# A change to a kernel

A Trainium2 kernel in raw Bass. Each change is traced through the code before it is run; then its result is given, and at the end why.

## The inputs

From the reference program:

~~~python
D_MODEL = 1024
BATCH = 1
SEQ = 1024
DEPTH = 1
HEAD_DIM = 64
POOL_WINDOWS = (2, 4, 8, 16)
POOL_GROUP = 64
POOL_WIDTH = POOL_GROUP * len(POOL_WINDOWS)
ATTN_CONFIGS = ((128, 1), (512, 4), (2048, 16))
HEADS_PER_GROUP = 4
N_ATTN_HEADS = HEADS_PER_GROUP * len(ATTN_CONFIGS)
ATTN_WIDTH = N_ATTN_HEADS * HEAD_DIM
MIX_WIDTH = POOL_WIDTH + ATTN_WIDTH
IN_PROJ_WIDTH = POOL_WIDTH + 3 * ATTN_WIDTH
ATTN_BLOCK = 64
PEER_HEADS = 8
PEER_N_KEYS = 128
PEER_N_EXPERTS = PEER_N_KEYS * PEER_N_KEYS
PEER_HALF = 128
PEER_QUERY_DIM = 2 * PEER_HALF
PEER_TOPK = 16
PEER_CHUNK = 128
RMS_EPS = 1e-6
NEG_INF = -1e30
kernel_name = "hybrid_pool_dilated_alibi_peer_block"
_drawn_inputs = setup_inputs
def setup_inputs(seed: int = 0) -> dict:
    key = jax.random.key(seed)
    ks = jax.random.split(key, 12)
    f32 = jnp.float32
    x = jax.random.normal(ks[0], (BATCH, SEQ, D_MODEL), f32)
    g_mix = 1.0 + 0.02 * jax.random.normal(ks[1], (DEPTH, D_MODEL), f32)
    w_in = jax.random.normal(ks[2], (DEPTH, D_MODEL, IN_PROJ_WIDTH), f32) * D_MODEL ** -0.5
    w_pool = jax.random.normal(ks[3], (DEPTH, len(POOL_WINDOWS), POOL_GROUP, POOL_GROUP), f32) * POOL_GROUP ** -0.5
    pool_scale = 1.0 + 0.02 * jax.random.normal(ks[4], (DEPTH, POOL_WIDTH), f32)
    w_out = jax.random.normal(ks[5], (DEPTH, MIX_WIDTH, D_MODEL), f32) * MIX_WIDTH ** -0.5
    g_ffn = 1.0 + 0.02 * jax.random.normal(ks[6], (DEPTH, D_MODEL), f32)
    w_peer_q = jax.random.normal(ks[7], (DEPTH, D_MODEL, PEER_HEADS * PEER_QUERY_DIM), f32) * D_MODEL ** -0.5
    peer_subkeys = jax.random.normal(ks[8], (DEPTH, PEER_HEADS, 2, PEER_N_KEYS, PEER_HALF), f32) * PEER_HALF ** -0.5
    peer_u = jax.random.normal(ks[9], (DEPTH, PEER_N_EXPERTS, D_MODEL), f32) * D_MODEL ** -0.5
    peer_v = jax.random.normal(ks[10], (DEPTH, PEER_N_EXPERTS, D_MODEL), f32) * PEER_HEADS ** -0.5
    g_final = 1.0 + 0.02 * jax.random.normal(ks[11], (D_MODEL,), f32)
    return {"x": x, "g_mix": g_mix, "w_in": w_in, "w_pool": w_pool, "pool_scale": pool_scale,
            "w_out": w_out, "g_ffn": g_ffn, "w_peer_q": w_peer_q, "peer_subkeys": peer_subkeys,
            "peer_u": peer_u, "peer_v": peer_v, "g_final": g_final}
def setup_inputs(seed=0):
    import zlib
    import numpy as np
    out = dict(_drawn_inputs(seed))
    spreads = {}
    factors = {'g_mix': 3.025, 'pool_scale': 9.841, 'g_final': 7.991, 'g_ffn': 8.0}
    for name, (base, spread) in spreads.items():
        noise = np.random.default_rng([zlib.crc32(name.encode()), seed]).standard_normal(out[name].shape)
        drawn = base * np.exp(spread * noise) if base else spread * noise
        out[name] = __import__('jax').numpy.asarray(drawn.astype(out[name].dtype))
    for name, factor in factors.items():
        out[name] = (out[name] * factor).astype(out[name].dtype)
    return out
~~~

## The kernel

This version passes the check below. Parts that the changes do not touch are left out, as marked.

~~~python
import concourse.bass as bass
from concourse import mybir
from contextlib import ExitStack
F32 = mybir.dt.float32
F32R = mybir.dt.float32r
U32 = mybir.dt.uint32
BF16 = mybir.dt.bfloat16
F16 = mybir.dt.float16
ALU = mybir.AluOpType
ACT = mybir.ActivationFunctionType
AX = mybir.AxisListType
P = 128
D = 1024
S = 1024
KC = D // P
NT = S // P
HALF = 512
DH = 64
GROUPS = 3
# ... lines 20 to 111 left out
def rows_added(n):
    g, u = divmod(n, UNITS_G)
    by_group = [ROWS_UNIT0, *[ROWS_UNIT] * (NG - 2), ROWS_UNIT_LAST]
    return sum(sum(rows) for rows in by_group[:g]) + (sum(by_group[g][:u]) if u else 0)
# ... lines 116 to 133 left out
QT = S // 4
# ... lines 135 to 159 left out
def build(nc, x, g_mix, w_in, w_pool, pool_scale, w_out, g_ffn, w_q, subkeys, u, u_rows, v, g_final,
          ident_c, iota_c, bias01_c, bias2_c, sel_c, edge_c, inv_c, out):
    ctx = ExitStack()
    with ctx:
# ... lines 164 to 185 left out
        wpool = at("wpool", 127.125, [P, 2, DH])
# ... lines 187 to 195 left out
        vt = [at(f"vt{s}", 154 + 28 * s, [P, 12, 4 * DH]) for s in range(2)]
# ... lines 197 to 203 left out
        lt = at("lt", 104, [P, 2, GROUPS, QT])
        mn = at("mn", 110, [P, 2, QT])
        sel = at("sel", 128, [P, 4, 2, P])
# ... lines 207 to 252 left out
        bank = [ctx.enter_context(nc.psum_tensor(f"bank{k}", [P, HALF], F32)) for k in range(6)]
# ... lines 254 to 274 left out
        xn_done = sem("xn_done")
# ... lines 276 to 293 left out
        al_st = sem("al_st")
        al_e = sem("al_e")
        bc_done = sem("bc_done")
        bc_mul = sem("bc_mul")
# ... lines 298 to 396 left out
        AL_LESS, AL_ALL = 5, 14
        BC_BANKS = (3, 4, 5, 2)
        BC_AHEAD = 6
        def score_bank(n):
            return 0 if n >= (GROUPS - 1) * UNITS and n % 2 else 4
        def stat_place(kind, g):
            return (2 + kind, g * QT) if g < GROUPS - 1 else (4 + kind, 0)
# ... lines 404 to 427 left out
        def _(sp):
# ... lines 429 to 449 left out
            for n in range(OUT_PIECES):
                load_piece(W_OUT0 + n, wout_d[n])
                if n == 1:
                    sp.wait_ge(s_done, 2 * 2 * UNITS)
                    sp.dma_start(sel[:, :, :, :], sel_c).then_inc(sel_in, 16)
# ... lines 455 to 469 left out
            def store_item(t):
                if query_of(t) is None:
                    sp.wait_ge(act_done, 2 * t + 2)
                    sp.dma_start(act_d[chunk_of(t)], act_st[:, t % 2, :]).then_inc(act_out[t % 2], 16)
            load_item(0)
            load_item(1)
            for t in range(2 * BODY1):
                load_item(t + 2)
                if t:
                    store_item(t - 1)
            with sp.Fori(BODY1, B0) as it:
                for s in range(2):
                    sp.wait_ge(lo_done, it * 2 + (W_U0 + s + 1))
                    sp.dma_start(w_raw[:, s, :], u_d[it * 2 + (2 + s - Q_PIECES)]).then_inc(raw_in[s], 16)
                    sp.wait_ge(act_done, it * 4 + 2 * s)
                    sp.dma_start(act_d[it * 2 + (s - 1 - Q_PIECES)], act_st[:, 1 - s, :]).then_inc(act_out[1 - s], 16)
            def store_strip(st):
                sp.wait_ge(gs_done, 8 * st + 8)
                sp.dma_start(g_d[st], g_st[:, st % 2, :, :]).then_inc(g_out[st % 2], 16)
            for t in range(2 * B0, 2 * C0):
                load_item(t + 2)
                store_item(t - 1)
                if t % 2 == 0 and t > 2 * B0:
                    store_strip(t // 2 - B0 - 1)
                if t == 2 * C0 - 4:
                    sp.wait_ge(xp_done, NGT)
                    for k in range(EARLY_TILES):
                        sp.dma_start(yg[k][:, :], x1_d[DT + k]).then_inc(ye_in, 16)
            def load_v(j):
                if j >= VR:
                    sp.wait_ge(vl_done, j - VR + 1)
                sp.dma_start(v_raw[:, j % VR, :], v[j, :, :]).then_inc(v_in[j % VR], 16)
            for it in range(C0, ITEM_BODIES):
                for t in (2 * it, 2 * it + 1):
                    if t + 2 < ITEMS:
                        load_item(t + 2)
                    store_item(t - 1)
                    if t == 2 * C0:
                        store_strip(STRIPS - 1)
            load_v(VR)
            store_item(ITEMS - 1)
            load_v(VR + 1)
            for s in range(2):
                sp.wait_ge(act_out[s], 16 * stores_before(ITEMS + s))
            sp.wait_ge(m1_done, 2 * ITEMS)
            sp.wait_ge(row_used, ROW_ITEMS)
            for k in range(EARLY_TILES, NGT):
                sp.dma_start(yg[k][:, :], x1_d[DT + k]).then_inc(yd_in, 16)
            for i in (FIRST, KEPT):
                sp.dma_start(y[i][:, :], x1_d[i]).then_inc(y_in, 16)
            load_a(sp, AR)
            for g in range(NG):
                for u in range(UNITS_G):
                    n = UNITS_G * g + u
                    if n + AR + 1 < N_UNITS:
                        load_a(sp, n + AR + 1)
                    if g and u < 2:
                        load_g(sp, g, 1, u + 2)
                    elif g + 1 < NG and u == 3:
                        load_first(sp, g + 1)
                    elif g + 1 < NG and 4 <= u < 8:
                        load_g(sp, g + 1, 0, u - 4)
                    elif g + 1 < NG and u >= 8:
                        load_g(sp, g + 1, 1, u - 8)
            sp.wait_ge(vl_done, NK)
            sp.wait_ge(pd_done, unit_of(NG - 1, VJ - 1) + 1)
            for i in range(KEPT):
                sp.dma_start(y[i][:, :], x1_d[i]).then_inc(yk_in, 16)
            sp.dma_start(gain2[:, :], bcast_row(g_final)).then_inc(gain_in, 16)
            for n, i in enumerate(FINAL[:-1]):
                sp.wait_ge(yo_done, n + 1)
                sp.dma_start(out_t[i], yo[:, n % 4, :]).then_inc(y_out[n % 4], 16)
            for c in range(2):
                cols = slice(c * HALF, (c + 1) * HALF)
                sp.wait_ge(yo_done, NT + c)
                sp.dma_start(out_t[FINAL[-1]][:, cols], yo[:, 3, cols]).then_inc(y_out[3], 16)
            for k in range(4):
                sp.wait_ge(y_out[k], 16 * (NT // 4 + (k == 3)))
        @block.gpsimd
        def _(pool):
# ... lines 550 to 555 stand in the diff
                lower(W_OUT0 + n, wo[n][:, 1, :], wo[n][:, 0, :])
            for n in range(Q_PIECES):
                lower(W_Q0 + n, w_lo[:, n % 2, :], w_hi[:, n % 2, :])
            def lower_u(it, s, parts=1):
                pool.wait_ge(hi_done, it * 2 + (W_U0 + s + 1))
                for k in range(parts):
                    cols = slice(k * D // parts, (k + 1) * D // parts)
                    ins = nc.gpsimd.tensor_tensor(w_lo[:, s % 2, cols], w_raw[:, s % 2, cols], w_hi[:, s % 2, cols],
                                                  ALU.subtract)
                ins.then_inc(lo_done, 1)
            def gather_u(k):
                if k >= RING:
                    pool.wait_ge(row_used, k - RING + 1)
                r, e = row_item(k)
                if e is None:
                    if r % P == 0:
                        pool.wait_ge(ids_done, r // P + 1)
                    nc.gpsimd.indirect_dma_start(u_row[k % RING][:, :], None, u_rows,
                                                 bass.IndirectOffsetOnAxis(ids[:, r:r + 1], 0)
                                                 ).then_inc(row_in[k % RING], 16)
                else:
                    c = e % EARLY_TILES * P + e // EARLY_TILES
                    nc.gpsimd.indirect_dma_start(u_row[k % RING][:, :], None, v_rows,
                                                 bass.IndirectOffsetOnAxis(ids[:, c:c + 1], 0)
                                                 ).then_inc(row_in[k % RING], 16)
            asked = [0]
            def gathers_u(upto):
                while asked[0] < min(upto, ROW_ITEMS):
                    gather_u(asked[0])
                    asked[0] += 1
            def rows_by(t):
                if t < GATHER_ITEM + len(FIRST_ASKS):
                    return FIRST_ASKS[t - GATHER_ITEM]
                if t < 2 * BODY1:
                    hp, part = divmod(t - Q_ITEM0 - 2, 2)
                    return (2 * ROWS_EARLY + sum(QUERY_ROWS[:hp]) + part * QUERY_ROWS[hp] // 2
                            + (3 if hp < 3 else 5))
                m = t - 2 * BODY1
                behind = ASKED_LESS[m] if m < len(ASKED_LESS) else 0
                return ROWS_Q + (ROWS_FRONT - ROWS_Q) * (t - 2 * BODY1) // (2 * B0 - 2 * BODY1) + 5 - behind
            for t in range(2 * B0):
                lower_u(0, t, 2)
                if t == GATHER_ITEM:
                    pool.wait_ge(x1_first, 16)
                    pool.wait_ge(x1_out, 16 * (NT - 1))
                    pool.wait_ge(xp_done, 1)
                if t >= GATHER_ITEM:
                    gathers_u(rows_by(t))
            for n in range(4 * PAIRS):
                if n:
                    pool.wait_ge(gj_done, 4 * n + 1)
                lower_u(B0 + n // 2, n % 2)
                gathers_u(ROWS_FRONT + RING + ROW_AT[n + 1])
            for n in range(2 * (ITEM_BODIES - C0)):
                lower_u(C0 + n // 2, n % 2)
                gathers_u(ROWS_C + RING - 2 + (n + 1) * ROWS_BODY_C // 2)
            gathers_u(ROW_ITEMS)
            def gather_d(k):
                if k >= DR:
                    pool.wait_ge(yd_done, k - DR + 1)
                elif k >= 2:
                    pool.wait_ge(row_used, last_item(ROW_PLACES[k - 2]) + 1)
                t, c = late_row(k)
                c += t * P
                nc.gpsimd.indirect_dma_start(d_row[k % DR][:, :], None, v_rows,
                                             bass.IndirectOffsetOnAxis(ids[:, c:c + 1], 0)).then_inc(d_in[k % DR], 16)
            for k in range(2):
                pool.wait_ge(g_out[k], 16 * PAIRS)
            for k in range(LATE_ROWS):
                gather_d(k)
        @block.scalar
        def _(act):
            def upper(n, dst):
                act.wait_ge(raw_in[n % 2], 16 * (n // 2 + 1))
                nc.scalar.activation(dst, w_raw[:, n % 2, :], ACT.Copy).then_inc(hi_done, 1)
            def upper_slot(n, m):
                if m >= 2:
                    act.wait_ge(pj_done, PIECE_BANKS[m - 2])
                upper(n, w_hi[:, n % 2, :])
            def norm_stats(k, i):
# ... lines 636 to 711 left out
            def projections(g):
# ... lines 713 to 717 left out
                for q in range(4):
                    n = 2 + 6 * g + q
                    dst = (qt if q < 2 else kt)[g % 2][:, q % 2, :].rearrange("p (r l) -> p r l", r=n_res)
                    for hf in range(2):
                        take(dst[:, :, hf * length // 2:(hf + 1) * length // 2],
                             lambda b: b[:, :].rearrange("p (l r) -> p r l", r=n_res),
                             -DH ** -0.5 if q < 2 else 1.0)
# ... lines 725 to 736 left out
                for j, (_, rows) in enumerate(turned_tiles(g)):
                    take(vt[g % 2][0:rows, j, :], lambda b: b[0:rows, 0:4 * DH])
# ... lines 739 to 751 left out
            for k in range(UNITS):
                exps(GROUPS - 1, k)
                if k in (2, 3, 5, 6):
                    n = (2, 3, 5, 6).index(k)
                    act.wait_ge(pool_ev, 4)
                    cols = slice(n % 2 * HALF, (n % 2 + 1) * HALF)
# ... lines 758 to 765 left out
            act.wait_ge(al_st, AL_LESS)
            nc.scalar.activation(lt[:, 0, :, :], lt[:, 0, :, :], ACT.Exp).then_inc(al_e, 1)
            for n in range(WO_EARLY + 2, OUT_PIECES - 1):
                upper(W_OUT0 + n, wo[n][:, 0, :])
            for n in range(4 * GROUPS):
                if n == 4:
                    upper(W_OUT0 + OUT_PIECES - 1, wo[OUT_PIECES - 1][:, 0, :])
                act.wait_ge(bc_mul, n + 1)
                cols = slice(n % 2 * HALF, (n % 2 + 1) * HALF)
                nc.scalar.activation(h_hi[:, 2 + n // 2, cols], ot[:, n // 2, cols], ACT.Copy).then_inc(mx_hi, 1)
            act.wait_ge(bc_done, 4 * GROUPS)
# ... lines 777 to 796 left out
            def take_item(t):
# ... lines 798 to 805 left out
                for hf in range(2):
                    cols = slice(hf * MH, (hf + 1) * MH)
# ... lines 808 to 864 left out
            early = slice(0, EARLY_TILES * P)
# ... lines 866 to 901 left out
            rest = slice(EARLY_TILES * P, ROWS)
# ... lines 903 to 956 left out
            for c in range(2):
                cols = slice(c * HALF, (c + 1) * HALF)
# ... lines 959 to 963 left out
        def _(dve):
# ... lines 965 to 982 left out
            def norm_lower(k, i):
                for c in range(2):
# ... lines 985 to 987 left out
                    cols = slice(tile * P, (tile + 1) * P)
# ... lines 989 to 994 left out
            for i in range(NT):
# ... lines 996 to 998 left out
                norm_apply(0, i, xs[:, i, :], normed(0, i)[:, :], xn_done)
# ... lines 1000 to 1048 left out
            def probs_out(g, k):
# ... lines 1050 to 1054 left out
                for j, (_, rows) in enumerate(tiles):
                    src = bank[6][0:rows, :].rearrange("p (e j q) -> p e j q", e=2, j=2)[:, :, j, :]
                    dst = pt[0:rows, n % 2, :, :].rearrange("p (e j) q -> p e j q", e=2)[:, :, j, :]
# ... lines 1058 to 1069 left out
            def quarter(kind, g):
                b, c0 = stat_place(kind, g)
                return bank[b][:, c0:c0 + QT].rearrange("p (r s) -> p s r", r=NRES[g])
# ... lines 1073 to 1075 left out
            for n in range(GROUPS * UNITS + 2):
# ... lines 1077 to 1087 left out
                if 0 <= m < 4:
                    cols = slice(m % 2 * HALF, (m % 2 + 1) * HALF)
# ... lines 1090 to 1095 left out
            for g in range(1, GROUPS):
                dve.wait_ge(st_done, 2 if g < last else 5)
                step(V.tensor_tensor(natural(mn[:, 0, :], g), natural(mn[:, 0, :], g), quarter(0, g), ALU.min),
                     al_st, al)
            for g in range(GROUPS):
                step(V.tensor_tensor(natural(lt[:, 0, g, :], g), natural(mn[:, 0, :], g), quarter(0, g),
                                     ALU.subtract), al_st, al)
# ... lines 1103 to 1105 left out
            for g in range(GROUPS):
                dst = quarter(1, g) if g else natural(mn[:, 1, :], g)
                step(V.tensor_tensor(dst, quarter(1, g), natural(lt[:, 0, g, :], g), ALU.mult), al_st, al)
            for g in range(1, GROUPS):
                step(V.tensor_tensor(natural(mn[:, 1, :], g), natural(mn[:, 1, :], g), quarter(1, g), ALU.add),
                     al_st, al)
            whole = bank[BC_BANKS[-1]][:, 0:QT]
            step(V.reciprocal(whole, mn[:, 1, :]), al_st, al)
            for g in range(GROUPS):
                step(V.tensor_tensor(lt[:, 0, g, :], lt[:, 0, g, :], whole, ALU.mult), al_st, al)
            assert al[0] == AL_ALL
            dve.wait_ge(ot_ev, GROUPS * UNITS)
            def mixed_low(n):
                cols = slice(n % 2 * HALF, (n % 2 + 1) * HALF)
# ... lines 1120 to 1122 left out
            for n in range(4 * GROUPS):
                cols = slice(n % 2 * HALF, (n % 2 + 1) * HALF)
                dve.wait_ge(bc_done, n + 1)
                V.tensor_tensor(ot[:, n // 2, cols], ot[:, n // 2, cols], bank[BC_BANKS[n % 4]][:, :],
                                ALU.mult).then_inc(bc_mul, 1)
# ... lines 1128 to 1132 left out
            for n, i in enumerate(ORDER):
# ... lines 1134 to 1136 left out
                for hf in range(2):
                    m = 2 * n + hf
                    dve.wait_ge(op_done, m + 1)
                    cols = slice(hf * HALF, (hf + 1) * HALF)
                    V.tensor_tensor(xs[:, i, cols], bank[(m + 2) % 4 if n else 6 + hf][:, :], xs[:, i, cols],
                                    ALU.add).then_inc(x1_done, 1)
                norm_scale(1, n, xs[:, i, :], normed(1, n), xn_done)
# ... lines 1144 to 1209 left out
            def dots(rows):
                for r in range(rows):
                    dot_row()
            def best_pairs(t, rows=(0, 0, 0)):
# ... lines 1214 to 1222 left out
                dots(rows[0])
                group([V.match_replace(rest_c[:, h, :], top2[:, h, 0:8], cand[:, h, :], -FAR) for h in range(PH)])
                group([V.max(top2[:, h, 8:16], rest_c[:, h, :]) for h in range(PH)])
                dots(rows[1])
# ... lines 1227 to 1230 left out
                dots(rows[2])
            def pair_keys(t, rows=(0, 0, 0, 0)):
# ... lines 1233 to 1244 left out
                for half, test, keys in ((0, ALU.is_ge, delta[:, :, :]), (1, ALU.is_equal, key_b[:, :, :])):
                    dots(rows[2 * half])
# ... lines 1247 to 1250 left out
                    dots(rows[2 * half + 1])
# ... lines 1252 to 1255 left out
            for t in range(NGT):
                best_pairs(DT + t)
                pair_keys(DT + t)
                cols = slice(t * P, (t + 1) * P)
# ... lines 1260 to 1289 left out
            def gate_words(hf):
                cols = slice(hf * TT[0] * P, hf * TT[0] * P + half_width(hf))
# ... lines 1292 to 1347 left out
            def add_first(g):
                dve.wait_ge(first_done, 2 * g + 2)
                for c in range(2):
                    cols = slice(c * HALF, (c + 1) * HALF)
# ... lines 1352 to 1355 left out
            def add_turn(g):
                dve.wait_ge(turn_done, g + 1)
                for c in range(2):
                    cols = slice(c * HALF, (c + 1) * HALF)
# ... lines 1360 to 1362 left out
            def add_kept(q, columns=range(2)):
                for c in columns:
                    dve.wait_ge(kept_done, q + 1 + (c if q == LAST else 0))
                    cols = slice(c * HALF, (c + 1) * HALF)
# ... lines 1367 to 1452 left out
            for c in range(2):
                cols = slice(c * HALF, (c + 1) * HALF)
# ... lines 1455 to 1457 left out
        def _(pe):
            def both_halves(lhs_hi, lhs_lo, banks, done, n=HALF, between=None, freed=None):
                for k in range(KC):
                    part = slice(k * P, (k + 1) * P)
# ... lines 1462 to 1472 left out
            def norm_turn(k, i):
                n0 = k * NT + i
                pe.wait_ge(xn_done, n0 + 1)
# ... lines 1476 to 1485 left out
            def first_pieces(c, hf, k0, k1):
                for k in range(k0, k1):
                    part = slice(k * P, (k + 1) * P)
# ... lines 1489 to 1515 left out
            def project_half(n, h, half):
# ... lines 1517 to 1520 left out
                for k in range(half * KC // 2, (half + 1) * KC // 2):
                    part = slice(k * P, (k + 1) * P)
# ... lines 1523 to 1546 left out
            def turn_v(g, j):
                first, rows = turned_tiles(g)[j]
                b = pj[0]
                early = g == 0 and first + rows <= HALF
                pe.wait_ge(pj_free, max(PJ_VT[g] - 2 * early, b - 3))
                for c in range(2):
                    ins = pe.transpose(bank[b % 4][0:rows, c * P:(c + 1) * P], v_turned(g, c)[:, first:first + rows],
# ... lines 1554 to 1565 left out
            def qk(g, k):
# ... lines 1567 to 1573 left out
                for e in range(2):
                    rows = slice(DH * e, DH * e + DH)
                    ins = pe.matmul(bank[score_bank(n) + e][:, 0:w], qt[g % 2][rows, c, b * P:(b + 1) * P],
                                    kt[g % 2][rows, c, k0:k0 + w], start=True, stop=True)
                ins.then_inc(qk_done, 1)
            def turn(g, k):
# ... lines 1580 to 1584 left out
                for e in range(2):
                    for j, (_, rows) in enumerate(tiles):
                        c0 = lo if j == 0 else P
                        ins = pe.transpose(bank[6][0:rows, (2 * e + j) * P:(2 * e + j + 1) * P],
                                           pr[:, n % 2, e, c0:c0 + rows], ident[:, :])
                ins.then_inc(pt_done, 1)
            def pv(g, k):
                n = g * UNITS + k
                c = k // NT
                pe.wait_ge(pt_ev, n + 1)
                if n:
                    pe.wait_ge(ot_ev, n)
                tiles = window(g, k % NT)[3]
                for e in range(2):
                    for j, (tile, rows) in enumerate(tiles):
                        ins = pe.matmul(bank[7][DH * e:DH * e + DH, 0:P],
                                        vt[g % 2][0:rows, tile, (2 * c + e) * DH:(2 * c + e + 1) * DH],
                                        pt[0:rows, n % 2, 2 * e + j, :], start=(j == 0), stop=(j == len(tiles) - 1))
                ins.then_inc(pv_done, 1)
            for k in range(4):
                project(2 + k)
            pe.wait_ge(cst_in, 16 * 5)
            pool_steps = (8, 18)
            for c in range(2):
                pe.wait_ge(pool_st, pool_steps[c])
                for hf in range(2):
                    if c:
                        pe.wait_ge(pool_ev, hf + 1)
                    for a in (0, DH):
                        ins = pe.matmul(bank[6 + hf][a:a + DH, :], wpool[a:a + DH, c, :],
                                        pa[a:a + DH, c, 8 + hf * HALF:8 + (hf + 1) * HALF], start=True, stop=True)
                    ins.then_inc(pool_mm, 1)
            projection_steps(0, 16, HALVES + len(turned_tiles(0)))
            pe.wait_ge(pool_ev, 4)
            def turn_stats(kind, g):
                per, steps = S // NRES[g], S // NRES[g] // 4
                runs = min(P, steps)
                nq = max(min(P, per) // runs, 1)
                b_, c0 = stat_place(kind, g)
                pick = ident[:, :].rearrange("p (r q l) -> p q r l", q=nq, l=runs)
                for b in range(NT):
                    t0 = b * P % per
                    for q in range(nq):
                        Q = t0 // steps + q
                        c = c0 + b * P // per * steps + t0 % steps
                        ins = pe.matmul(bank[b_][32 * Q:32 * Q + 32, c:c + P // nq],
                                        stats[:, kind, g, 4 * b:4 * b + 32], pick[:, q],
                                        start=True, stop=True)
                ins.then_inc(st_done, 1)
            pe.wait_ge(pj_free, PJ_G[0])
            qk(0, 0)
            asked = 1
            projection_steps(1, 0, steps_by(1, -1))
            for n in range(GROUPS * UNITS):
                g, k = n // UNITS, n % UNITS
                turn(g, k)
                while asked < min(n + (3 if n + 1 >= (GROUPS - 1) * UNITS else 2), GROUPS * UNITS):
                    if asked % UNITS == 0:
                        pe.wait_ge(pj_free, PJ_G[asked // UNITS])
                    qk(asked // UNITS, asked % UNITS)
                    asked += 1
                if n:
                    pv((n - 1) // UNITS, (n - 1) % UNITS)
                if g + 1 < GROUPS:
                    projection_steps(g + 1, steps_by(g + 1, k - 1) if k or g == 0 else 0, steps_by(g + 1, k))
                m = n - (GROUPS - 1) * UNITS - 2
                if 0 <= m < 8 and m % 2 == 0:
                    if m == 0:
                        pe.wait_ge(stat_pad, 1)
                    turn_stats(m // 4, m // 2 % 2)
            pv(GROUPS - 1, UNITS - 1)
            for kind in range(2):
                if kind == 0:
                    pe.wait_ge(s_done, 2 * GROUPS * UNITS)
                turn_stats(kind, GROUPS - 1)
            def out_block(i, k):
                toks = slice(ORDER[i] * P, (ORDER[i] + 1) * P)
                for lhs, rhs in ((h_hi, 0), (h_hi, 1), (h_lo, 0)):
                    for h in range(2):
                        ins = pe.matmul(bank[(2 * i + 2 + h) % 4 if i else 6 + h][:, :], lhs[:, k, toks],
                                        wo[k][:, rhs, h * HALF:(h + 1) * HALF],
                                        start=(k == 0 and rhs == 0 and lhs is h_hi),
                                        stop=(k == KC - 1 and lhs is h_lo))
                        if k == KC - 1 and lhs is h_lo:
                            ins.then_inc(op_done, 1)
            pe.wait_ge(ot_ev, GROUPS * UNITS)
            for i in range(2):
                for k in range(2):
                    if i == 0:
# ... lines 1674 to 1697 stand in the diff
                    pe.wait_ge(x1_done, 2 * i - 2)
                for k in range(2 if i == 1 else 0, KC):
                    out_block(i, k)
                    if i == 2 and k == 1:
                        norm_turn(1, 0)
                    if i == NT - 1 and k == KC - 3:
                        norm_turn(1, i - 1)
                if 1 < i < NT - 1:
                    norm_turn(1, i - 1)
            def project_gathered(hp):
                n, b = W_Q0 + hp, pj[0]
                pe.wait_ge(lo_done, n + 1)
                pe.wait_ge(pj_free, b - 3)
                for k in range(KC):
                    part = slice(k * P, (k + 1) * P)
                    for lhs, rhs in ((w_hi, h_hi), (w_hi, h_lo), (w_lo, h_hi)):
                        ins = pe.matmul(bank[b % 4][:, 0:ROWS], lhs[:, n % 2, part], rhs[:, k, DS:S],
                                        start=(k == 0 and lhs is w_hi and rhs is h_hi),
                                        stop=(k == KC - 1 and lhs is w_lo))
                ins.then_inc(pj_done, 1)
                pj[0] = b + 1
            def key_scores(n, hp, b, m0, m):
                for t in range(m0, m0 + m):
                    ins = pe.matmul(b[:, (t - m0) * NK:(t - m0 + 1) * NK], q2[:, hp % 2, t * P:(t + 1) * P],
                                    sk[:, hp, :], start=True, stop=True)
                ins.then_inc(sc_done, 1)
            def gathered_scores(hp):
                pe.wait_ge(pj_free, PJ_IN + hp + 1)
                if hp >= 4:
                    pe.wait_ge(sc_free, hp - 3)
                key_scores(hp, hp, bank[4 + hp % 4], 0, NGT)
            pe.wait_ge(hl_done, LO_BANKS + 2 * (NT - 1))
            pe.wait_ge(x1_done, 2 * NT)
            project_gathered(0)
            norm_turn(1, NT - 1)
            project_gathered(1)
            pe.wait_ge(hl_done, 2 * LO_BANKS)
            pe.wait_ge(sk_in, 16)
            for hp in range(2, Q_PIECES):
                gathered_scores(hp - 2)
                project_gathered(hp)
            for hp in (Q_PIECES - 2, Q_PIECES - 1):
                gathered_scores(hp)
            def chunk(it, s, first, between=None, freed=None):
                pe.wait_ge(lo_done, it * 2 + (W_U0 + s + 1))
                if first:
                    pe.wait_ge(pj_free, PJ_ALL)
                else:
                    pe.wait_ge(act_done, it * 4 + (2 * s - 2))
                s %= 2
                both_halves(w_hi[:, s, :], w_lo[:, s, :], [bank[2 * s], bank[2 * s + 1]], m1_done, MH, between,
                            freed)
            for t in range(2 * BODY1):
                chunk(0, t, t < 2)
                hp = query_of(t - 1)
                if hp is not None:
                    pe.wait_ge(act_done, 2 * t)
                    if hp == 0:
                        pe.wait_ge(ids_done, NGT)
                    for q in range(2):
                        pe.wait_ge(sc_free, Q_PIECES + 2 * (hp - 1) + q + 1 if hp else Q_PIECES)
                        key_scores(Q_PIECES + 2 * hp + q, hp, bank[4 + q], TT[0] * q, TT[q])
            with pe.Fori(BODY1, B0 - 1) as it:
                for s in range(2):
                    chunk(it, s, False)
            def turn_route(table):
                if table == 0:
                    pe.wait_ge(route_done, 1)
                for n in (2 * table, 2 * table + 1):
                    if n >= 2:
                        pe.wait_ge(rt_ev, n - 1)
                    for q in range(TT[n % 2]):
                        ins = pe.transpose(bank[4 + n % 2][:, q * P:(q + 1) * P],
                                           route[:, table, TT[0] * (n % 2) + q, :], ident[:, :])
                    ins.then_inc(rt_done, 1)
            def turn_in(s):
                def between(k):
                    if (s, k) in TURN_AT:
                        turn_route(TURN_AT.index((s, k)))
                return between
# ... lines 1778 to 1865 left out
def kernel(x, g_mix, w_in, w_pool, pool_scale, w_out, g_ffn, w_peer_q, peer_subkeys, peer_u, peer_v, g_final):
# ... lines 1867 to 1883 left out
    ins = {
# ... lines 1885 to 1887 left out
        "w_pool": arr(np.asarray(w_pool)[0].reshape(2, 2 * DH, DH).transpose(1, 0, 2)),
# ... lines 1889 to 1906 left out
    sel = np.zeros((P, 4, 2, P), np.float32)
    for h in range(4):
        for quarter in range(4):
            sel[32 * quarter + h, quarter, h // 2, DH * (h % 2):DH * (h % 2) + DH] = 1.0
# ... lines 1911 to 1913 left out
    for g, w in enumerate((2, 4, 8, 16)):
        rows = slice(DH * (g % 2), DH * (g % 2) + DH)
        n = np.clip(t + w // 2, 0, S) - np.clip(t - w // 2, 0, S)
        edge[rows, g // 2, :] = (1.0 / n).astype(np.float32)
        inv[rows, g // 2] = 1.0 / w
    ins |= {"ident_c": np.eye(P, dtype=np.float32),
            "iota_c": np.ascontiguousarray(np.broadcast_to(np.arange(P, dtype=np.float32), (P, P))),
            "bias01_c": arr(bias01), "bias2_c": arr(bias2), "sel_c": sel, "edge_c": edge, "inv_c": inv}
# ... lines 1922 to 1928 left out
~~~

## The check

Each version is built for the chip and then run in the instruction-level simulator with its race detector on. The run must end, and the outputs must be finite and agree with the reference within bounds. A version can fail by a data race, a semaphore race, a deadlock, NaN or inf, wrong values, a read of memory that it has not written, or a refusal by the build. The simulator fills memory that was never written with NaN and refuses most reads of bytes that still belong to an earlier tile.

## Change 1, to the kernel above

~~~diff
--- before.py
+++ after.py
@@ -550,6 +550,7 @@
             def lower(n, dst, hi):
                 pool.wait_ge(hi_done, n + 1)
                 nc.gpsimd.tensor_tensor(dst, w_raw[:, n % 2, :], hi, ALU.subtract).then_inc(lo_done, 1)
+            pool.wait_ge(xn_done, NT // 2)
             for n in range(IN_PIECES):
                 lower(n, w_lo[:, n % 2, :], w_hi[:, n % 2, :])
             for n in range(OUT_PIECES):
@@ -1674,24 +1675,27 @@
                         pe.wait_ge(mx_lo, 2 * k + 2)
                         pe.wait_ge(lo_done, W_OUT0 + k + 1)
                     out_block(i, k)
-            def spread(n):
+            def spread_pair(n):
                 g, c = n // 4, n // 2 % 2
-                pe.wait_ge(al_st, AL_ALL - GROUPS + 1 if n < 3 else AL_ALL)
+                pe.wait_ge(al_st, AL_ALL - GROUPS + 1 if n == 0 else AL_ALL)
                 if n >= 4:
-                    pe.wait_ge(bc_mul, n - 3)
+                    pe.wait_ge(bc_mul, n - 2)
                 for q in range(2):
-                    ins = pe.matmul(bank[BC_BANKS[n % 4]][:, q * QT:(q + 1) * QT], sel[:, 2 * (n % 2) + q, c, :],
-                                    lt[:, 0, g, :], start=True, stop=True)
-                ins.then_inc(bc_done, 1)
+                    for k in range(2):
+                        rows = slice(DH * k, DH * k + DH)
+                        ins = pe.matmul(bank[BC_BANKS[(n + k) % 4]][:, q * QT:(q + 1) * QT],
+                                        sel[rows, 2 * k + q, c, :], lt[rows, 0, g, :], start=True, stop=True)
+                        if q:
+                            ins.then_inc(bc_done, 1)
             pe.wait_ge(sel_in, 16)
-            for n in range(BC_AHEAD):
-                spread(n)
+            for n in range(0, BC_AHEAD, 2):
+                spread_pair(n)
             for k in range(2, KC):
                 pe.wait_ge(mx_lo, 2 * k + 2)
                 pe.wait_ge(lo_done, W_OUT0 + k + 1)
                 out_block(0, k)
-                for n in range(BC_AHEAD + 2 * (k - 2), min(BC_AHEAD + 2 * (k - 1), 4 * GROUPS)):
-                    spread(n)
+                if BC_AHEAD + 2 * (k - 2) < 4 * GROUPS:
+                    spread_pair(BC_AHEAD + 2 * (k - 2))
             pe.wait_ge(bc_mul, 4 * GROUPS)
             for i in range(1, NT):
                 if i >= 2:
~~~

### Trace

1. The diff, hunk by hunk.
   - Pool stream: one added line, `pool.wait_ge(xn_done, NT // 2)`, before the first `lower`. It touches semaphore `xn_done` (value 4) and delays `lo_done`, `w_lo` and the `w_raw` slots.
   - PE stream: `spread(n)` becomes `spread_pair(n)`. It touches `al_st`, `bc_mul`, `bc_done`, banks 3, 4, 5, 2, and the operands `sel` and `lt`, now cut to 64 rows.
   - PE callers: `range(0, BC_AHEAD, 2)`, and one conditional pair per `k` in place of two singles.

2. Piece indices and operands. Even n gives n and n+1 the same `g, c = n // 4, n // 2 % 2`: n=0 gives g=0, c=0; n=6 gives 1, 1; n=10 gives 2, 1. The old piece n+k read `sel[:, 2 * (n % 2) + q, c, :]`, which is index 2k+q. The new one reads `sel[rows, 2 * k + q, c, :]`, the same index.

3. Does cutting the contraction to 64 rows lose terms? The host fills `sel[32 * quarter + h, quarter, h // 2, ...] = 1.0` for h in 0..3, and the rest stays zero. Quarter 0 is nonzero on rows 0..3, quarter 1 on 32..35, quarter 2 on 64..67, quarter 3 on 96..99. For k=0, rows 0:64 cover quarters 0 and 1. For k=1, rows 64:128 cover quarters 2 and 3. The rows dropped only contributed products with zero, so the values are kept. `lt[rows, 0, g, :]` takes the same rows as `sel`, so the partitions match. The operands are [64,128] and [64,256], starting at partition 0 or 64, which are legal row-tile starts. The output is 128 partitions by QT=256 fp32, half a bank.

4. Do two row tiles meet in one bank? The Trainium skill's PSUM page warns that TensorE writes from different row tiles of one tiling mode into one bank and quadrant at the same time raise a collision. The new order is q=0 k=0, q=0 k=1, q=1 k=0, q=1 k=1. For n=0 the banks are 3, 4, 3, 4; for n=2 they are 5, 2, 5, 2; for n=4 they are 3, 4, 3, 4 again. Since n is even, `(n + k) % 4` has the parity of k. Rows 0:64 therefore only write banks 3 and 5, and rows 64:128 only write banks 4 and 2. No bank of the pair sequence is shared between the tiles. The neighbouring `out_block(0, k)` writes banks 6 and 7. `out_block` for i=1 uses banks (2+2+h)%4, banks 0 and 1, and i=2 uses banks 2 and 3, both after `pe.wait_ge(bc_mul, 4 * GROUPS)`. That closes the collision question among the pairs and against `out_block`.

5. Accumulation flags. Both q writes have `start=True, stop=True` in one bank, at columns 0:256 and 256:512. The second start clears written-bits but not data, and nothing accumulates afterwards in these columns. The data of q=0 survives.

6. Does `bc_done` rise too early? The increment is inside the k loop under `if q`. After q=1 k=0 it is n+1, and after q=1 k=1 it is n+2. DVE piece n waits `bc_done >= n + 1` and reads `bank[BC_BANKS[n % 4]]`. At value 1, bank 3 has both halves: q=0 k=0 and q=1 k=0 are issued at or before the increment. At that time PE may be writing bank 4, while DVE reads bank 3. At value 2, bank 4 is whole. The tensor-engine page states that matmuls, row-tiled ones included, complete in program order, so the increment covers the earlier halves. The total is six pairs times 2 = 12, matching ACT's `act.wait_ge(bc_done, 4 * GROUPS)`.

7. Is a bank overwritten before DVE has read it? Pair n writes the banks of pieces n-4 and n-3. Piece n-3 is multiplied when `bc_mul` is n-2, and the wait is `bc_mul, n - 2`. n=4 waits 2 (pieces 0, 1; banks 3, 4). n=6 waits 4 (pieces 2, 3; banks 5, 2). n=10 waits 8. Each is exact.

8. The `al_st` threshold. AL_ALL is 14 and GROUPS is 3, so n=0 waits 12 and all others wait 14. The last three DVE steps are the `lt` products with `whole`, numbered 12, 13, 14. Pair 0 reads `lt` group 0, final at step 12. `whole` lies in bank 2 and is read through step 14; can PE touch bank 2 earlier? Only pair 2 reaches bank 2, with k=1, and it waits 14 by the `else AL_ALL` arm. Pair 0 writes banks 3 and 4. Bank 3 held `quarter(1, 0)` and `quarter(1, 1)`, bank 4 `quarter(0, 2)`; their last readers are the minimum, difference, product and sum steps, all before the reciprocal at step 11. Piece 2 used to wait for 12 and now waits for 14, which is only later. This threshold holds.

9. Can the pairing deadlock? Pair 4 waits for `bc_mul` 2, met from pair 0's `bc_done` 1 and 2. Previously `spread(5)` waited for the same 2 before any `out_block(0, 2)`. Pair 6, after `out_block(0, 2)`, waits 4, as `spread(7)` did. Pair 4 is issued before the `mx_lo` 6 wait, and that needs pieces 0 and 1 multiplied and lowered. For k=2, 3, 4 the condition gives n=6, 8, 10; k=5 gives 12 and stops. The printed DVE multiply waits on `bc_done` alone. Pieces 0 to 11 are each produced once, so no cycle appears.

10. `sel` in SBUF is loaded once on the sync queue with `sel_in` += 16, and `pe.wait_ge(sel_in, 16)` still stands before the first pair. The later halves read the same tensor.

11. The new Pool wait. `norm_apply(0, i, ..., xn_done)` runs on DVE for i in 0..7, so 4 is reached after tile 3. Can those four steps need Pool's `lo_done`? PE consumes them by `norm_turn`, waiting `xn_done, n0 + 1`. A 512-token half needs tiles 0..3 turned before a projection over it can use `w_lo`, so the natural data flow has four tiles normed before any use of `lo_done`. A cycle could close if ACT put a third `upper` ahead of its norm steps for tile 3, or the sync queue put a third piece load ahead of x tile 3: a third load reuses a `w_raw` slot that `lower` must read first. Those lines (429 to 449, 636 to 711, 1476 to 1515) are left out. No printed line shows such an order.

12. Does the wait disturb ordering elsewhere? It sits before all Pool work and only delays. `w_lo` and `wo` writes come later than before, and their consumers wait on `lo_done`. `xn_done` only grows in the printed increments, also for the second norm, so `>= 4` stays true and no reset is shown.

13. Weighing. The pair's values, banks, written-bits, counts and thresholds all close. The riskiest new access is pair 2's write of bank 2 over `whole`, closed by `AL_ALL if n != 0` in effect, that is `AL_ALL - GROUPS + 1 if n == 0 else AL_ALL`. Next is the two row tiles among the pairs, closed by the parity of `BC_BANKS[(n + k) % 4]`. The remaining doubt is a start-up cycle through `xn_done` in lines left out. The forecast is that the version passes.

Verdict before the run: it passes the check (chance of passing: 88 in 100).

### Result

The version passed the check. It also gave the right result on a Trainium2 chip.

## Why change 1 passed

A near version failed with a data race:

~~~text
PsumBankConflict: PSUM bank conflict (core 0): PE WRITE(bank2) and the earlier DVE READ(bank2) both use PSUM bank 2, partitions 0-31, and nothing orders them: the earlier instruction is DVE instruction #407 and engine PE is only synchronized with DVE instructions through #406.
Prior Instruction I-8951 : DVE TensorTensor wait:S[al_st]>=12 out=[dt.float32@lt_86_set+256:[[1536, 128], [1, 256]]] in=[dt.float32@lt_86_set+256:[[1536, 128], [1, 256]], dt.float32@bank2_set:[[512, 128], [1, 256]]] op=AluOpType.mult  update:S[al_st]++1
[cut]
~~~

From that version to this one:

~~~diff
--- before.py
+++ after.py
@@ -1678,5 +1678,5 @@
             def spread_pair(n):
                 g, c = n // 4, n // 2 % 2
-                pe.wait_ge(al_st, AL_ALL - GROUPS + 1 if n < 3 else AL_ALL)
+                pe.wait_ge(al_st, AL_ALL - GROUPS + 1 if n == 0 else AL_ALL)
                 if n >= 4:
                     pe.wait_ge(bc_mul, n - 2)
~~~

Both halves of a pair share one `al_st` wait, and pair 2 writes banks 5 and 2. Bank 2 (`BC_BANKS[-1]`) also holds `whole`, the reciprocal read by the last three of the 14 `al_st` steps. The printed steps end with the reciprocal as step 11 and the products on `lt` groups 0, 1 and 2 as steps 12, 13 and 14.

`AL_ALL - GROUPS + 1 if n == 0 else AL_ALL` makes pair 2 wait for 14, after the last read of `whole`. Pair 0 may start at 12, because it reads only `lt` group 0 and writes banks 3 and 4.

The near version had `n < 3`, so pair 2 waited only for 12. Its message names DVE instruction #407: it waits for `al_st` 12, multiplies `lt_86_set+256` (group 1) by bank 2, and PE is ordered only through #406. The printed part of the message does not name the PE instruction by id; only pair 2's wait differs between the two versions, so it is a k=1 matmul of pair 2. The deciding rule, a PE write and a DVE read of one bank and quadrant need an order between them, is in the message and in the PSUM page of the Trainium skill.

In the kernel before the change, piece 3 was a separate `spread(3)`, which waited for `AL_ALL`; `spread(2)` wrote only bank 5.

The trace in hindsight. The forecast was right. Step 8 decided it: it counted `whole` as read through step 14 and tied pair 2 to the wait for 14.

Step 8 is false in "Only pair 2 reaches bank 2": pairs 6 and 10 write banks 5 and 2 as well, later and behind `bc_mul`. Step 4 is false in saying the `out_block` calls for i=1 and i=2 come "both after" the wait for `bc_mul`: `out_block(1, 0)` and `out_block(1, 1)` are issued before the pairs, on banks 0 and 1, which the pairs never use.

Step 11 rested on left-out lines and an assumed data flow; the pass settles that the added Pool wait closes no cycle.

To carry over. When matmuls with separate waits are merged under one wait, take the strictest threshold any of them needs, counting the last reader of each PSUM bank written as well as the producer of each operand.
